# A change to a kernel

A Trainium2 kernel in raw Bass. Each change is traced through the code before it is run; then its result is given, and at the end why.

## The inputs

From the reference program:

~~~python
D_MODEL = 1024
BATCH = 1
SEQ = 256
DEPTH = 2
CTX_LEN = 256
GRID_W = 64
CHUNK = 64
CONV_W = 5
EPS = 1e-6
SSD_HEAD_DIM = 64
SSD_INNER = D_MODEL
SSD_HEADS = SSD_INNER // SSD_HEAD_DIM
SSD_GROUPS = 2
SSD_STATE = 128
SSD_CONV_DIM = SSD_INNER + 2 * SSD_GROUPS * SSD_STATE
GLA_HEADS = 4
GLA_KEY = D_MODEL // 2
GLA_VAL = D_MODEL
GLA_DK = GLA_KEY // GLA_HEADS
GLA_DV = GLA_VAL // GLA_HEADS
GLA_GATE_RANK = 16
GLA_GATE_NORM = 16.0
GDN_DK = 128
GDN_DV = 128
GDN_QK_HEADS = D_MODEL // GDN_DK
GDN_V_HEADS = 2 * GDN_QK_HEADS
GDN_KEY = GDN_QK_HEADS * GDN_DK
GDN_VAL = GDN_V_HEADS * GDN_DV
GDN_CONV_DIM = 2 * GDN_KEY + GDN_VAL
D_FF = ((8 * D_MODEL + 3 * 256 - 1) // (3 * 256)) * 256
EV_SPLITS = (SSD_INNER, SSD_CONV_DIM, SSD_HEADS, SSD_HEADS,
             GLA_KEY, GLA_KEY, GLA_VAL, GLA_VAL, GLA_GATE_RANK, GLA_GATE_RANK)
EV_IN = sum(EV_SPLITS)
EV_OUT = SSD_INNER + GLA_VAL
OD_IN = sum(OD_SPLITS)
OD_OUT = GDN_VAL
~~~

The reference program's inputs, by name, type and shape:

~~~text
x: float32 [1, 256, 1024]
c: float32 [1, 1024]
ctx: float32 [1, 256, 1024]
c_ctx: float32 [1024]
mod_w: float32 [2, 1024, 6144]
mod_b: float32 [2, 6144]
norm_mix: float32 [2, 1024]
norm_ffn: float32 [2, 1024]
ffn_w1: float32 [2, 1024, 2816]
ffn_w3: float32 [2, 1024, 2816]
ffn_w2: float32 [2, 2816, 1024]
ev_w_in: float32 [1, 1024, 5696]
ssd_conv_w: float32 [1, 5, 1536]
ssd_conv_b: float32 [1, 1536]
ssd_dt_bias: float32 [1, 2, 16]
ssd_a_log: float32 [1, 2, 16]
ssd_d: float32 [1, 16]
ssd_norm: float32 [1, 1024]
gla_gate_w: float32 [1, 2, 16, 512]
gla_gate_b: float32 [1, 2, 512]
gla_norm: float32 [1, 256]
ev_w_out: float32 [1, 2048, 1024]
od_w_in: float32 [1, 1024, 6208]
gdn_conv_w: float32 [1, 5, 4096]
gdn_dt_bias: float32 [1, 2, 16]
gdn_a_log: float32 [1, 2, 16]
gdn_norm: float32 [1, 128]
od_w_out: float32 [1, 2048, 1024]
final_norm: float32 [1024]
~~~

## The kernel

This version passes the check below. Parts that the changes do not touch are left out, as marked.

~~~python
from contextlib import ExitStack
import numpy as np
import concourse.bass as bass
from concourse import mybir
P = 128
F32 = mybir.dt.float32
ALU = mybir.AluOpType
ACT = mybir.ActivationFunctionType
AX_X = mybir.AxisListType.X
D = 1024
KC = D // P
CTX = 256
LAT = 256
T = CTX + LAT
TT = T // P
# ... lines 16 to 20 left out
D_FF = ((8 * D + 3 * 256 - 1) // (3 * 256)) * 256
FC = D_FF // P
SSD_H = 16
SSD_P = 64
SSD_G = 2
GHP = SSD_H // SSD_G * SSD_P
GLA_H = 4
GLA_DK = 128
GLA_DV = 256
GLA_NORM = 16.0
RANK = 16
# ... lines 32 to 35 left out
CB = 256
RING = 3
LEV = 7
XBC_T = (D + 2 * SSD_G * P) // P
# ... lines 40 to 45 left out
    at = 0
# ... lines 47 to 53 left out
ROWV = {"dtb0": 0, "alog0": 32, "dskip": 64, "dtb1": 80, "alog1": 112}
NROW = 144
CI = {"ident": 0, "ones": 1, "le": 2, "ge": 3, "gt": 4, "lt": 5, "lvl0": 6, "lvl1": 14, "msk0": 22, "msk1": 30, "pick": 38}
NCONST = 39
LOG_EXP, SILU = 6, 18
# ... lines 59 to 88 left out
    near = near_masks()
# ... lines 90 to 117 left out
LATE_AT = {("xbc", 0): (0,), ("xbc", 1): (1,), ("xbc", 2): (2,), ("xbc", 3): (3,), ("xbc", 4): (4,), ("xbc", 5): (5,),
# ... lines 119 to 130 stand in the diff
        self.stages = {}
# ... lines 132 to 135 left out
        self.seven = {}
        self.down = {}
    def block(self, stage, cols, kc, outs_end, group_of=None):
        if outs_end == "z":
            self.n_z += 2
            release = ("z", self.n_z)
        elif outs_end in ("up", "down"):
            release = (outs_end, group_of)
        elif outs_end is None:
            self.n_rows += 1
            release = ("rows", self.n_rows)
        elif outs_end:
            self.n_out += outs_end
            release = ("done", self.n_out)
        else:
            self.n_used += 1
            release = ("used", self.n_used)
        self.blocks.append((cols, kc, release))
        return len(self.blocks) - 1
    def stage(self, name, pieces):
        groups = []
        for parts, outs in pieces:
            first = self.n_out
            ids = [self.block(name, cols, kc, outs if i == len(parts) - 1 else 0)
                   for i, (cols, kc) in enumerate(parts)]
            groups.append((ids, first))
        self.stages[name] = groups
def make_plan():
    p = Plan()
    def sevens(name):
        for j in range(*SEVENS[name]):
            p.seven[name, j] = p.block(name, CB, KC, "up", (name, j))
# ... lines 168 to 170 left out
    def layer_tail(i):
        downs(f"out{i}")
        p.stage(f"ff{i}", [([(CB, KC)], 2)] * PLAIN[i])
        sevens(f"up{i}")
        downs(f"dn{i}")
# ... lines 176 to 183 stand in the diff
    p.late = []
    p.stage("mod0", [([(2 * CB, KC // 2)] * 2, 1)] * MOD_FIRST)
    with_late("xbc", XBC_T // 2)
# ... lines 187 to 203 left out
        part = mat[r0:r0 + kc * P, c0:c0 + cols].reshape(kc, P, cols).transpose(1, 0, 2)
# ... lines 205 to 274 left out
def backbone(nc, x_in, w_in, cols_in, rows_in, gate_in, const_in, out):
    plan = make_plan()
    ctx = ExitStack()
    with ctx:
        def sb(name, shape):
            name += "_sb"
            return ctx.enter_context(nc.sbuf_tensor(name, shape, F32))
        def sem(name):
            return ctx.enter_context(nc.semaphore(name))
        xT = sb("xT", [P, KC, T])
        hT = sb("hT", [P, KC, T])
# ... lines 286 to 297 left out
        ws = sb("ws", [P, 9216])
        arena = sb("arena", [P, 20480])
        extra = sb("extra", [P, 3072])
        psum = ctx.enter_context(nc.psum_tensor("psum", [P, 8, 512], F32))
# ... lines 302 to 305 left out
        def cl(name, i=0, n=1):
            return cols[:, COLS[name][0] + i:COLS[name][0] + i + n]
        def area(where, start, *dims):
            n = int(np.prod(dims))
            a = where[:, start:start + n]
            assert start + n <= where.shape[1], (start, dims)
            names = "abcd"[:len(dims)]
            if len(dims) == 1:
                return a
            kw = {names[i]: dims[i] for i in range(len(dims) - 1)}
            return a.rearrange(f"p ({' '.join(names)}) -> p {' '.join(names)}", **kw)
# ... lines 317 to 319 left out
        row_bc = small[:, 0:NROW]
# ... lines 321 to 326 left out
        tmp128 = area(small, 896, TT, 32)
# ... lines 328 to 335 left out
        mixT = area(arena, 0, 16, T)
        sides = area(arena, FC * T, 4, 4, CTX)
        first_copy, second_copy, fourth_copy, gate_near, gate_far, up_near, up_far = (ws[:, 512 + CTX * n:512 + CTX * (n + 1)] for n in range(7))
        weight_sums = area(ws, 2304, 2, 4, 4 * P)
        hidden_sums = [area(where, at, HALF_FC, CTX) for where, at in ((extra, 0), (arena, FC * T + 4 * KC // 2 * CTX), (ws, 6400))]
        UP_COPIES = (first_copy, second_copy, fourth_copy)
        UP_SUMS = [weight_sums[:, n] for n in range(2)]
# ... lines 343 to 345 left out
        OUT_SIDES = [[[area(arena, at, 4, CTX) for at in ats] for ats in two]
                     for two in (((18432, 19456, 10240), (12288, 13312, 14336)), ((8192, 9216, 10240), (11264, 12288, 13312)))]
        z0 = area(arena, 0, TT, D)
        x0 = area(arena, 8192, TT, D)
        y0 = area(arena, 12288, TT, D)
# ... lines 351 to 361 left out
        KEYS_AFTER = 2048
        q0 = area(arena, 4096, TT, GLA_H, P)
        k0 = area(arena, 4096 + KEYS_AFTER, TT, GLA_H, P)
        v0 = area(arena, 8192, TT, D)
        r0 = area(arena, 12288, TT, D)
# ... lines 367 to 381 left out
        gate = extra[0:2 * RANK + 1, 2048:3072]
# ... lines 383 to 477 left out
            return ty, ab, 2 * s + ab, ty * 4 + 2 * s + ab
# ... lines 479 to 487 stand in the diff
        def unit_weights(stage, j):
            n = plan.seven[stage, j]
            return n, ring[:, (n - FIRST) % RING, :].rearrange("p (k c m n) -> p k c m n", k=2, c=4, m=2)
        def unit_sums(stage, j):
# ... lines 492 to 497 stand in the diff
            return divmod(k, len(DOWN_PAIRS[stage]))
        def down_block(stage, k):
            n, part = plan.down[stage][k], down_part(stage, k)[1]
# ... lines 501 to 507 left out
        def down_products(stage, k, bank=4):
# ... lines 509 to 524 left out
        def done_at(stage, g, tiles=0):
# ... lines 526 to 529 left out
        def half_width(a, i):
            return a[:, 0:(2 - i) * P].rearrange("p (s l) -> p s l", l=P)
# ... lines 532 to 556 left out
        s_done = sem("gemm_done")
        s_drained = [sem(f"bank_drained{i}") for i in range(4)]
        s_out = sem("stored")
        s_gate = sem("gate_loaded")
        s_mod1 = [sem(f"mod1_weights_ready{i}") for i in range(2)]
        steps = {e: sem(f"{e}_step") for e in ("act", "dve", "pool")}
        S = {n: sem(n) for n in """
            ab_ln ab_raw beta c_ready decay dt_ln dt_raw edge edge_sums eps_set final_ready gk
            gk_ln gk_raw gl_ready gla_att gla_exp gla_far gla_kdec gla_lv gla_masked gla_near gla_out
            gla_qk gla_scores gla_taken gla_zeroed h_ready hidden k_tok k_tok1 k_tr k_tr1 l2_ln l2_mul l2_rs
            l2_sq l2_sum merged gated_last mix_rs mix_transposed mixed banks_zeroed mod_columns mod_copied mod_rows mod_taken mod1_used rows_copied rows_spread rs scaled
            square square_used ssd_bc ssd_diag ssd_dt ssd_exp ssd_masked ssd_p ssd_pair ssd_r ssd_seg ssd_summed ssd_x ssd_y
# ... lines 569 to 573 left out
        s_x = sem("stream_loaded")
# ... lines 575 to 579 left out
        def up_counts():
            made, copied, added = [], [], []
            for stage, (first, end) in SEVENS.items():
                gated = stage.startswith("up")
                made += [("p1", stage, first), ("p2", stage, first)]
                copied.append(("p1", stage, first))
                for j in range(first, end):
                    made += [("p6", stage, j), ("p7", stage, j)]
                    made += [("p2", stage, j)] if j > first else []
# ... lines 589 to 598 stand in the diff
            return [{name: n + 1 for n, name in enumerate(names)} for names in (made, copied, added)]
        U = {n: sem(f"up_{n}") for n in "products copies adds sums sides".split()}
        W = {n: sem(f"down_{n}") for n in "products sums paired copied added".split()}
        PRODUCT, COPY, ADD = up_counts()
        block = ctx.enter_context(nc.Block())
        def drained(eng, b):
            eng.wait_ge(s_drained[b % 4], b // 4 + 1)
        def in_order(eng, steps):
            counts = {}
            def own(ins, s):
                counts[id(s)] = counts.get(id(s), 0) + 1
                eng.wait_ge(s, counts[id(s)])
            def link(ins):
                own(ins.then_inc(steps, 1), steps)
            return link, own
        def out_of(stage, g, f=0):
            return plan.stages[stage][g][1] + f
        CONVS = {"xbc": dict(tiles=XBC_T, n_tr=10, q_tiles=0, w="conv_w0"),
                 "qkv": dict(tiles=32, n_tr=32, q_tiles=8, w="conv_w1")}
# ... lines 618 to 631 left out
        NORM_AT = {"mix0": (0, 0), "ffn0": (1, 16), "mix1": (2, 32), "ffn1": (3, 48), "fin": (4, 56)}
# ... lines 633 to 636 left out
        def _(sp):
            consts = const_in.rearrange("p (a b) -> p a b", b=P)
            out1 = plan.down["out1"][0]
            sp.dma_start(cols[:, :], cols_in).then_inc(s_in, 16)
            sp.dma_start(rows[:, :], rows_in).then_inc(s_in, 16)
            sp.dma_start(const[:, 0:6, :], consts[:, 0:6, :]).then_inc(s_in, 16)
            sp.dma_start(const[:, NCONST - 1:NCONST, :], consts[:, NCONST - 1:NCONST, :]).then_inc(s_in, 16)
            for n, (ncol, kc, release) in enumerate(plan.blocks):
# ... lines 645 to 650 stand in the diff
                    sp.dma_start(const[:, 6:NCONST - 1, :], consts[:, 6:NCONST - 1, :]).then_inc(s_levels, 16)
                if n == out1:
                    sp.wait_ge(s_done, out_of("z1", 7) + 1)
# ... lines 654 to 675 left out
        def _(pe):
            def mm(o, l, r, start=True, stop=True, **kw):
                return nc.tensor.matmul(o, l, r, start=start, stop=stop, **kw)
# ... lines 679 to 705 left out
            def between(stage, g):
                if stage == "qk0" and g == 0:
                    turn_dt()
                for half in LATE_AT.get((stage, g), ()):
                    late_half(half)
# ... lines 711 to 765 left out
            def gemm_tok(stage, g, tiles, begun=0):
                ids, first = plan.stages[stage][g]
                w = slot(ids[0], CB, KC)
                block_ready(ids[0])
                for f in range(begun, len(tiles) // 2):
                    bank_free(first + f)
                    for jj in range(2):
                        for c in range(KC):
                            j = tiles[2 * f + jj]
                            o = psum[:, (first + f) % 4, jj * CB:(jj + 1) * CB]
                            if stage == "z1":
                                last = paired_mm(o, c, j, w[:, c, :])
                            else:
                                last = mm(o, hT[:, c, j * P:(j + 1) * P], w[:, c, :], start=(c == 0), stop=(c == KC - 1))
                    last.then_inc(s_done, 1)
                    if f == 0 and stage != "v0":
                        between(stage, g)
# ... lines 783 to 859 left out
            def conv_stage(stage):
# ... lines 861 to 878 left out
                if first < end:
                    for g in range(max(first - 2, 0), first):
# ... lines 881 to 888 stand in the diff
                for t in (info["tiles"] - 2, info["tiles"] - 1):
                    transpose_conv(stage, t)
            def transpose_conv(stage, t):
# ... lines 892 to 895 left out
                dest = conv_dest(stage, t)
# ... lines 897 to 916 left out
                pe.wait_ge(conv_sems["xbc"]["tr_taken"], 10)
# ... lines 918 to 976 left out
# ... lines 977 to 985 stand in the diff
# ... lines 986 to 1047 left out
            def gates(j):
                if j > 0:
                    pe.wait_ge(S["gk"], j)
                for d in DIRS:
                    last = mm(psum[:, 4 + d, :], glT[:, j * P:(j + 1) * P], gate[:, d * 512:(d + 1) * 512])
                last.then_inc(S["gk_raw"], 1)
            def key_tokens(h):
                if h - 1 > 0:
                    pe.wait_ge(S["k_tok"], h - 1)
                for j in range(TT):
                    last = nc.tensor.transpose(psum[:, 6 + h % 2, j * P:(j + 1) * P], k0[:, j, h], ident)
                last.then_inc(S["k_tr"], 1)
            def gla():
# ... lines 1061 to 1069 stand in the diff
                    c = cms(f"lvl{d}", 8)
# ... lines 1071 to 1165 left out
            def downs(stage, tag, meanwhile=None):
                i = int(stage[-1])
                parts = len(DOWN_PAIRS[stage])
                def tokens(q, member, u):
                    return token_halves(down_tokens(stage, q)[member], i)[u]
                for k in range(parts * (D // CB)):
# ... lines 1172 to 1210 left out
                    else:
# ... lines 1212 to 1218 left out
                        if part == 0 and g > 0:
                            pe.wait_ge(W["added"], done_at(stage, g))
                        product(b3, b3_at // CTX, True, raw_weights(1, 0), lambda q: tokens(q, 1, 0)).then_inc(W["products"], 1)
                    if k == 0 and meanwhile:
                        meanwhile()
# ... lines 1224 to 1234 stand in the diff
                    return last
                def raw_tokens(k, u):
                    return lambda c: token_halves(hT[:, 4 * k + c, i * CTX:T], i)[u]
# ... lines 1238 to 1503 left out
            pe.wait_ge(S["c_ready"], 1)
# ... lines 1505 to 1529 stand in the diff
                transpose_mix("gla", o0, 8, TT)
                pe.wait_ge(S["mixed"], 16)
# ... lines 1532 to 1545 left out
        def _(act):
            link, own = in_order(act, steps["act"])
            def f(o, i, func, **kw):
                return nc.scalar.activation(o, i, func, **kw)
            def load_tables(n):
                nc.scalar.add_instruction(mybir.InstLoadActFuncSet(name=nc.get_next_instruction_name(), ins=[], outs=[], act_func_set_id=n))
# ... lines 1552 to 1556 left out
            def late_copy(q):
                act.wait_ge(S["late_rows"], q + 1)
                if q > 0:
                    act.wait_ge(S["late_columns"], q)
                own(f(late_row, psum[:, 4, :], ACT.Copy).then_inc(S["late_copied"], 1), S["late_copied"])
# ... lines 1562 to 1664 left out
            def log1p_exp_neg_abs(o, i, s):
                link(f(o, i, ACT.Abs))
                link(f(o, o, ACT.Exp, scale=-1.0))
                own(f(o, o, ACT.Ln, bias=1.0).then_inc(s, 1), s)
# ... lines 1669 to 1703 left out
            def gate_logs(j):
                act.wait_ge(S["gk_raw"], j + 1)
                if j > 0:
                    act.wait_ge(S["gk"], j)
                log1p_exp_neg_abs(gtmp.rearrange("p (a b) -> p a b", a=2), psum[:, 4:6, :], S["gk_ln"])
            def mixed(tag, n_tiles, at, scale, dest, width):
                for t in range(n_tiles):
# ... lines 1711 to 1739 stand in the diff
# ... lines 1740 to 1797 left out
            def ffn(i):
# ... lines 1799 to 1806 left out
                stage, width = f"up{i}", slice(0, (2 - i) * P)
                first_copied(stage, PLAIN[i])
                for j in range(PLAIN[i], FC):
# ... lines 1810 to 1812 left out
                    own(f(gate_near[:, width], gate_near[:, width], ACT.Silu).then_inc(U["copies"], 1), U["copies"])
                    if j + 1 < FC:
                        first_copied(stage, j + 1)
                    act.wait_ge(U["products"], PRODUCT["p3", stage, j])
# ... lines 1817 to 1823 stand in the diff
                    act.wait_ge(U["adds"], ADD["near", stage, j - 1])
                copied(stage, j, SEVEN_HOMES[stage][2][0])
            def second_copied(stage, j):
                act.wait_ge(U["products"], PRODUCT["p6", stage, j])
                if j > SEVENS[stage][0]:
                    act.wait_ge(U["adds"], ADD["up_near", stage, j - 1])
                copied(stage, j, SEVEN_HOMES[stage][2][1])
# ... lines 1831 to 1836 stand in the diff
                act.wait_ge(W["products"], down_products(stage, k, 1))
                if g > 0:
                    act.wait_ge(W["added"], done_at(stage, g))
# ... lines 1840 to 2019 left out
            for i in range(2):
                b = out_of("small0", 0, i)
                half = slice(i * CTX, (i + 1) * CTX)
                act.wait_ge(s_done, b + 1)
                f(glT[0:2 * RANK, half], psum[0:2 * RANK, b % 4, 0:CTX], ACT.Copy)
                f(dtT[:, half], psum[32:64, b % 4, 0:CTX], ACT.Copy).then_inc(s_drained[b % 4], 1)
# ... lines 2026 to 2035 stand in the diff
            norm("ffn0")
            ffn(0)
# ... lines 2038 to 2041 left out
            for p in range(8):
                act.wait_ge(S["mix_transposed"], MIX_AT["gdn"][0] + p + 1)
                own(f(mixT1[:, 2 * p:2 * p + 2, :].rearrange("p a b -> p (a b)"), psum[:, 6 + p % 2, :], ACT.Copy,
                      scale=cl("gdn_norm")).then_inc(S["mixed"], 1), S["mixed"])
# ... lines 2046 to 2049 left out
        def _(dve):
            link, own = in_order(dve, steps["dve"])
            V = nc.vector
            def tt(o, a, b, op):
                return V.tensor_tensor(o, a, b, op)
            def stt(o, a, sc, b, op0, op1):
                return V.scalar_tensor_tensor(out=o, in0=a, scalar=sc, in1=b, op0=op0, op1=op1)
            def ts(o, a, s1, s2, op0, op1=None):
                return V.tensor_scalar(o, a, s1, s2, op0, op1) if op1 else V.tensor_scalar(o, a, s1, None, op0)
# ... lines 2059 to 2075 left out
            def late_taken(q):
                at = 4 * (MOD_FIRST + q)
                dve.wait_ge(S["late_columns"], q + 1)
                m = mod[:, 0, at:at + 4]
                link(V.tensor_reduce(m, four_rows(5), AX_X, ALU.add))
                own(tt(m, m, bc(cl("mod_b", at, 4), 2, 2), ALU.add).then_inc(S["late_taken"], 1), S["late_taken"])
# ... lines 2082 to 2108 left out
            def conv_stage(stage):
# ... lines 2110 to 2142 left out
                def besides(t):
# ... lines 2144 to 2149 left out
                    if stage == "qkv" and t == 6:
                        dve.wait_ge(S["edge"], 2)
# ... lines 2152 to 2157 stand in the diff
                    if stage == "qkv" and t >= 20 and t % 2 == 0:
                        l2_taken(t // 2 - 10)
                    besides(t)
                for g in range(first, end):
                    near_bank, far_bank = SEVEN_BANKS[stage][2], SEVEN_BANKS[stage][1]
                    one, two, four = (half_width(a, 0) for a in SEVEN_HOMES[stage][2])
# ... lines 2164 to 2180 left out
                    l2_taken(7)
# ... lines 2182 to 2192 stand in the diff
                        own(tt(g_mask[:, d, g], psum[:, g, :].rearrange("p (a b) -> p a b", a=TT), bc(upto_incl[d], 1, TT), ALU.mult).then_inc(S["ssd_masked"], 1), S["ssd_masked"])
# ... lines 2194 to 2245 left out
                accumulate(15)
# ... lines 2247 to 2252 stand in the diff
                    y = y0[:, :, t * P:(t + 1) * P]
                    own(tt(y, y, bc(group_rs[:, :, t // 4], 2, P), ALU.mult).then_inc(S["merged"], 1), S["merged"])
            def gate_taken(j):
# ... lines 2256 to 2268 stand in the diff
                    d, k, h0, j = pair_at(p)
# ... lines 2270 to 2299 left out
                def attention(p):
                    d, k, h0, j = pair_at(p)
                    dve.wait_ge(S["gla_scores"], p + 1)
                    near, n = near_tile[j % 2], tiles_done(p)
# ... lines 2304 to 2307 left out
                    else:
                        if n > 0:
                            dve.wait_ge(S["gla_att"], n)
                        own(V.tensor_reduce(near_sum, near.rearrange("p h (l c) -> p h c l", c=32), AX_X, ALU.add).then_inc(S["gla_near"], 1), S["gla_near"])
                    if k < 3:
# ... lines 2313 to 2321 stand in the diff
                for p in range(16):
# ... lines 2323 to 2329 left out
                taken(15)
# ... lines 2331 to 2336 stand in the diff
                        o = o0[:, j, h * GLA_DV:(h + 1) * GLA_DV]
                        ins = stt(o, o, stat[:, j * 4 + h:j * 4 + h + 1], r0[:, j, h * GLA_DV:(h + 1) * GLA_DV], ALU.mult, ALU.mult)
# ... lines 2339 to 2342 left out
            def out_sums(i):
# ... lines 2344 to 2348 left out
                t1, t2, t4 = (OUT_SIDES[i][0][n][:, :, 0:(2 - i) * P].rearrange("p c (s l) -> p c s l", l=P) for n in range(3))
# ... lines 2350 to 2352 left out
            def out_begun(i):
# ... lines 2354 to 2357 left out
                for q in range(4, 8):
# ... lines 2359 to 2393 stand in the diff
                    dve.wait_ge(U["copies"], COPY["p1", stage, j])
                    own(tt(gate_near[:, width], first_copy[:, width], psum[:, 7, width], ALU.add).then_inc(U["adds"], 1), U["adds"])
                    dve.wait_ge(U["products"], PRODUCT["p7", stage, j])
# ... lines 2397 to 2424 left out
            def down_taken(stage, g):
# ... lines 2426 to 2428 left out
                width = slice(0, (2 - i) * P)
                second = slice(CTX, CTX + (2 - i) * P)
                own_half = slice(half, half + (2 - i) * P)
                (c11, c12), (c21, c22) = (token_halves(a[:, 0:T - i * CTX], i) for a in down_out)
                def half_of(bank, part):
# ... lines 2434 to 2439 stand in the diff
                            x = x.rearrange("p (r w) -> p r w", w=GRID_W)
                            y = y.rearrange("p (w r) -> p r w", r=ROWS)
                        ins = stt(x, y, mod[:, i, at + t, s:s + 1], x, ALU.mult, ALU.add)
                    own(ins.then_inc(W["added"], 1), W["added"])
# ... lines 2444 to 2456 left out
            def downs(stage, begun=1):
                parts = len(DOWN_PAIRS[stage])
                for k in range(parts * (D // CB)):
                    if k + 1 >= begun and k + 1 < parts * (D // CB):
                        down_added_weights(stage, k + 1)
                    if k % parts == parts - 1:
# ... lines 2463 to 2470 stand in the diff
                    dve.wait_ge(s_done, b + 1)
                    tt(hidden[:, t, lo:T], gate_act[:, lo:T], psum[:, b % 4, lo:T], ALU.mult).then_inc(s_drained[b % 4], 1)
                    dve.wait_ge(s_drained[b % 4], b // 4 + 1)
# ... lines 2474 to 2603 left out
            own(copy(row_bc, psum[:, 7, 0:NROW]).then_inc(S["rows_copied"], 1), S["rows_copied"])
            modulation0()
# ... lines 2606 to 2617 stand in the diff
            norm("ffn0")
            ffn(0)
# ... lines 2620 to 2652 left out
            def tt(o, a, b):
                return G_.tensor_tensor(o, a, b, ALU.mult)
# ... lines 2655 to 2665 left out
            pool.wait_ge(conv_sems["xbc"]["tr_taken"], 10)
# ... lines 2667 to 2744 left out
    xT = np.concatenate([w["ctx"][0], w["x"][0]]).T.reshape(KC, P, T).transpose(1, 0, 2).reshape(P, -1)
# ... lines 2746 to 2755 left out
~~~

## The check

Each version is built for the chip and then run in the instruction-level simulator with its race detector on. The run must end, and the outputs must be finite and agree with the reference within bounds. A version can fail by a data race, a semaphore race, a deadlock, NaN or inf, wrong values, a read of memory that it has not written, or a refusal by the build. The simulator fills memory that was never written with NaN and refuses most reads of bytes that still belong to an earlier tile. The race detector takes semaphore waits and drains, with what follows from them, as order. Queue order serves between TensorE's matmuls and transposes, except in the row-tile case below; on another engine it does not order a compute instruction's write after an earlier compute instruction's read, whatever the distance. It also counts as data races, when nothing orders them, two engines on one PSUM bank and 32-partition quadrant, reads included; two matmuls from different row tiles of one tiling mode into one bank and quadrant; and two Pool instructions in which different Q7 cores both read or both write the same 16 partitions, the cores being counted from each operand's start partition. A wait on an engine's compute instruction covers its earlier compute instructions. Most reads of SBUF or PSUM bytes last written under another tensor's name are refused, padding included.

## Change 1, to the kernel above

~~~diff
--- before.py
+++ after.py
@@ -119,12 +119,13 @@
            ("small0", 0): (6,), ("qk0", 0): (7,), ("qk0", 1): (8,), ("qk0", 2): (9,), ("v0", 3): (10, 11),
            ("r0", 0): (12,), ("r0", 1): (13,), ("r0", 2): (14,), ("r0", 3): (15,)}
 PLAIN = (1, 1)
-SEVENS = {"up0": (PLAIN[0], FC), "up1": (PLAIN[1], FC)}
+SEVENS = {"qk0": (0, 4), "v0": (1, 4), "r0": (0, 4), "up0": (PLAIN[0], FC), "up1": (PLAIN[1], FC)}
 HALF_FC = FC // 2
 DOWN_PAIRS = {"out0": (4, 4), "dn0": (4, 4, HALF_FC - 8), "out1": (4, 4), "dn1": (4, 4, HALF_FC - 8)}
 DOWN_AT = {name: sum(len(DOWN_PAIRS[n]) for n in list(DOWN_PAIRS)[:k]) * (D // CB) for k, name in enumerate(DOWN_PAIRS)}
 PAIRED_AT = {"out0": 0, "dn0": 4, "out1": 4 + HALF_FC, "dn1": 8 + HALF_FC}
-SIDES_AT = {"out0": 0, "up0": 4, "out1": 5, "up1": 9}
+SIDES_AT = {"qk0": 0, "v0": 0, "r0": 0, "out0": 1, "up0": 5, "out1": 6, "up1": 10}
+TOKENS_DOWN = ("v0", "r0")
 class Plan:
     def __init__(self):
         self.blocks = []
@@ -176,8 +177,11 @@
     def with_late(name, n):
         groups = []
         for g in range(n):
-            p.stage(name, [([(CB, KC)], 2)])
-            groups += p.stages[name]
+            if name in SEVENS and g >= SEVENS[name][0]:
+                p.seven[name, g] = p.block(name, CB, KC, "up", (name, g))
+            else:
+                p.stage(name, [([(CB, KC)], 2)])
+                groups += p.stages[name]
             for half in LATE_AT.get((name, g), ()):
                 p.late.append(p.block("late", 2 * CB, KC // 2, None if half % 2 else 0))
         p.stages[name] = groups
@@ -479,9 +483,13 @@
         def batch(b):
             s, ty = b // 2, b % 2
             return s, ty, ty * 4 + 2 * s
-        SEVEN_HOMES = {"up0": (sides, UP_SUMS, UP_COPIES), "up1": (sides, UP_SUMS, UP_COPIES)}
-        SEVEN_BANKS = {"up0": ((4, 6), 5, 7), "up1": ((4, 6), 5, 7)}
-        LATENTS_ONLY = {"up0": 0, "up1": 1}
+        HEAD_SIDES = xT[:, :, :].rearrange("p a b -> p (a b)").rearrange("p (n c l) -> p n c l", n=4, c=4)
+        HEAD_SUMS = [area(ws, at, 4, 4 * P) for at in (4096, 6144)]
+        HEAD_COPIES = [ws[:, 8192 + CTX * n:8192 + CTX * (n + 1)] for n in range(3)]
+        HEAD = (HEAD_SIDES, HEAD_SUMS, HEAD_COPIES)
+        SEVEN_HOMES = {"qk0": HEAD, "v0": HEAD, "r0": HEAD, "up0": (sides, UP_SUMS, UP_COPIES), "up1": (sides, UP_SUMS, UP_COPIES)}
+        SEVEN_BANKS = {"qk0": ((2, 0), 1, 3), "v0": ((0, 2), 3, 1), "r0": ((0, 2), 3, 1), "up0": ((4, 6), 5, 7), "up1": ((4, 6), 5, 7)}
+        LATENTS_ONLY = {"qk0": 0, "v0": 0, "r0": 0, "up0": 0, "up1": 1}
         UNITS = [(stage, j) for stage in SEVENS for j in range(*SEVENS[stage])]
         def unit_no(stage, j):
             return UNITS.index((stage, j))
@@ -492,6 +500,19 @@
             return SEVEN_HOMES[stage][1][unit_no(stage, j) % 2]
         def unit_bank(stage, j):
             return SEVEN_BANKS[stage][0][unit_no(stage, j) % 2]
+        def unit_dests(stage, j):
+            quarters = {}
+            for m in range(2):
+                t = 2 * j + m
+                if stage == "qk0":
+                    a = q0[:, :, t] if t < 4 else k0[:, :, t - 4]
+                else:
+                    a = (v0 if stage == "v0" else r0)[:, :, t * P:(t + 1) * P]
+                a = a.rearrange("p (s u) x -> p u s x", u=2)
+                quarters[m, 0], quarters[m, 1] = a[:, 0], a[:, 1]
+            return quarters[0, 0], quarters[0, 1], quarters[1, 1], quarters[1, 0]
+        def unit_scale(stage, j):
+            return GLA_DK ** -0.5 if stage == "qk0" and j < 2 else 1.0
         def raw_halves(tile):
             return [raw[:, tile, :, PAD + P * u:PAD + P * (u + 1)] for u in range(2)]
         def down_part(stage, k):
@@ -589,10 +610,16 @@
                     made.append(("p5", stage, j))
                     made += [("p1", stage, j + 1)] if j + 1 < end else []
                     made += [("p3", stage, j), ("p4", stage, j)]
-                    copied += [("u2", stage, j), ("u4", stage, j)]
+                    copied.append(("u2", stage, j))
+                    copied += [("up_near", stage, j - 1)] if stage == "r0" and j > first else []
+                    copied.append(("u4", stage, j))
                     copied += [("near", stage, j)] if gated else []
                     copied += [("p1", stage, j + 1)] if j + 1 < end else []
+                    copied += [("near", stage, j)] if stage == "r0" else []
                     copied.append(("far", stage, j))
+                    copied += [("up_far", stage, j)] if stage == "r0" else []
+                copied += [("up_near", stage, end - 1)] if stage == "r0" else []
+                for j in range(first, end):
                     added += [("near", stage, j), ("up_far", stage, j)]
                     added += [("far", stage, j)] if gated else []
                     added.append(("up_near", stage, j))
@@ -645,6 +672,9 @@
                 if n == plan.stages["ff0"][0][0][0]:
                     sp.wait_ge(S["gla_taken"], 16)
                     sp.dma_start(gdn_mask, consts[:, NCONST:, :]).then_inc(s_masks, 16)
+                if n == plan.stages["mod1"][1][0][1]:
+                    sp.wait_ge(U["products"], PRODUCT["p4", "r0", 3])
+                    sp.dma_start(xT[:, :, :], x_in.rearrange("p (a b) -> p a b", b=T)).then_inc(s_x, 16)
                 if n == 0:
                     sp.dma_start(xT[:, :, :], x_in.rearrange("p (a b) -> p a b", b=T)).then_inc(s_x, 16)
                 if n == plan.stages["xbc"][3][0][0]:
@@ -881,8 +911,7 @@
                         for f in range(2):
                             drained(pe, out_of(stage, g, f))
                     sevens(stage, turned)
-                    pe.wait_ge(U["copies"], COPY["far", stage, end - 1])
-                    pe.wait_ge(U["adds"], ADD["up_near", stage, end - 1])
+                    units_taken(stage)
                 if stage == "qkv":
                     gemm_tok("z1", 0, (2, 3))
                     l2_sums(7)
@@ -977,9 +1006,7 @@
             def ssd():
                 late_columns(4)
                 edges(0)
-                for g in (2, 3):
-                    for i in range(2):
-                        drained(pe, out_of("qk0", g, i))
+                units_taken("qk0")
                 for g in range(SSD_G):
                     for j in range(TT):
                         last = mm(psum[:, g, j * P:(j + 1) * P], bT[:, g, j * P:(j + 1) * P], cT[:, g, j * P:(j + 1) * P])
@@ -1061,9 +1088,7 @@
                 pe.wait_ge(s_levels, 16)
                 pe.wait_ge(S["late_taken"], LATE)
                 pe.wait_ge(S["k_tok"], GLA_H)
-                for g in (2, 3):
-                    for i in range(2):
-                        drained(pe, out_of("r0", g, i))
+                units_taken("r0")
                 pe.wait_ge(S["gla_zeroed"], 1)
                 def near_levels(p, hh):
                     d, k, h, j = pair_at(p)
@@ -1224,11 +1249,21 @@
                 norm_total(tag)
                 if tag != "fin":
                     keep_clock(4)
+            def units_taken(stage):
+                last = SEVENS[stage][1] - 1
+                pe.wait_ge(U["copies"], COPY["far", stage, last])
+                pe.wait_ge(U["adds"], ADD["up_near", stage, last])
             def sevens(stage, after=None):
                 first, end = SEVENS[stage]
                 i = LATENTS_ONLY[stage]
                 spread, far_bank, near_bank = SEVEN_HOMES[stage][0], *SEVEN_BANKS[stage][1:]
                 def product(bank, weights, tokens, start=True):
+                    if stage in TOKENS_DOWN:
+                        for s in range(2):
+                            for c in range(4):
+                                last = mm(psum[:, bank, s * P:(s + 1) * P], tokens(c)[:, s, :], weights(c), start=start and s + c == 0, stop=c == 3,
+                                          skip_group_check=not start or s == 1)
+                        return last
                     for c in range(4):
                         last = mm(half_width(psum[:, bank, :], i), weights(c), tokens(c), start=start and c == 0, stop=c == 3,
                                   skip_group_check=not start)
@@ -1505,25 +1540,37 @@
             modulation0()
             conv_stage("xbc")
             small0()
-            for g in range(4):
-                gemm("qk0", g, lambda c: hT[:, c, :], KC)
+            drained(pe, out_of("xbc", XBC_T // 2 - 1, 0))
+            drained(pe, out_of("xbc", XBC_T // 2 - 1, 1))
+            drained(pe, out_of("small0", 0, 0))
+            drained(pe, out_of("small0", 0, 1))
+            sevens("qk0", lambda g: between("qk0", g))
             ssd()
             pe.wait_ge(s_gate, 16)
             pe.wait_ge(S["gl_ready"], 1)
             pe.wait_ge(S["ssd_exp"], 16)
             pe.wait_ge(S["z_taken"], 8)
-            for g in range(4):
-                gates(g)
-                if g == 1:
-                    pe.wait_ge(S["ssd_y"], 16)
-                gemm_tok("v0", g, (0, 1, 2, 3), 1 if g == 0 else 0)
+            gates(0)
+            gemm_tok("v0", 0, (0, 1, 2, 3), 1)
+            gates(1)
+            pe.wait_ge(S["ssd_y"], 16)
+            drained(pe, out_of("v0", 0, 0))
+            drained(pe, out_of("v0", 0, 1))
+            def next_gates(g):
+                if g < 3:
+                    gates(g + 1)
+            sevens("v0", next_gates)
             pe.wait_ge(S["gk"], TT)
             between("v0", 3)
             transpose_mix("ssd", y0, 8, TT)
             pe.wait_ge(S["mixed"], 8)
-            for g in range(4):
-                key_tokens(g)
-                gemm_tok("r0", g, (0, 1, 2, 3))
+            units_taken("v0")
+            key_tokens(0)
+            def next_keys(g):
+                between("r0", g)
+                if g < 3:
+                    key_tokens(g + 1)
+            sevens("r0", next_keys)
             late_columns(LATE - 1)
             gla()
             def gla_transposes():
@@ -1711,29 +1758,35 @@
                     act.wait_ge(S["mix_transposed"], MIX_AT[tag][0] + t + 1)
                     own(f(dest[:, at + t, :], psum[:, 6 + t % 2, 0:width], ACT.Copy, scale=scale(t)).then_inc(S["mixed"], 1), S["mixed"])
             def keys_and_queries():
-                for t in range(8):
-                    if t in (1, 5):
-                        late_copy(3 + t // 4)
-                    b = out_of("qk0", t // 2, t % 2)
+                first_copied("qk0", 0)
+                for g in range(4):
+                    unit_copied("qk0", g)
+                    if g % 2 == 0:
+                        late_copy(3 + g // 2)
+                    if g == 0:
+                        load_tables(LOG_EXP)
+                        act.wait_ge(S["dt_raw"], 1)
+                        log1p_exp_neg_abs(tmp128, dt, S["dt_ln"])
+                        act.dma_start(gate, gate_in).then_inc(s_gate, 16)
+            def gla():
+                for i in range(2):
+                    b = out_of("v0", 0, i)
                     act.wait_ge(s_done, b + 1)
-                    f(q0[:, :, t] if t < 4 else k0[:, :, t - 4], psum[:, b % 4, :].rearrange("p (a b) -> p a b", b=P),
-                      ACT.Copy, scale=GLA_DK ** -0.5 if t < 4 else 1.0).then_inc(s_drained[b % 4], 1)
+                    f(v0[:, 2 * i:2 * i + 2, 0:CB], psum[:, b % 4, :].rearrange("p (a b) -> p a b", a=2), ACT.Copy).then_inc(s_drained[b % 4], 1)
                     act.wait_ge(s_drained[b % 4], b // 4 + 1)
-            def gla():
-                for stage, dest, func in (("v0", v0, ACT.Copy), ("r0", r0, ACT.Silu)):
-                    if stage == "r0":
-                        late_copy(5)
-                        mixed("ssd", 8, 0, lambda t: cl("ssd_norm", t), mixT, T)
-                    for g in range(4):
-                        if stage == "v0" and g > 0:
-                            gate_logs(g)
-                        for i in range(2):
-                            if stage == "r0" and g % 2 == 1 and i == 1:
-                                late_copy(6 + g // 2)
-                            b = out_of(stage, g, i)
-                            act.wait_ge(s_done, b + 1)
-                            f(dest[:, 2 * i:2 * i + 2, g * CB:(g + 1) * CB], psum[:, b % 4, :].rearrange("p (a b) -> p a b", a=2), func).then_inc(s_drained[b % 4], 1)
-                            act.wait_ge(s_drained[b % 4], b // 4 + 1)
+                gate_logs(1)
+                first_copied("v0", 1)
+                for g in range(1, 4):
+                    unit_copied("v0", g)
+                    if g < 3:
+                        gate_logs(g + 1)
+                late_copy(5)
+                mixed("ssd", 8, 0, lambda t: cl("ssd_norm", t), mixT, T)
+                first_copied("r0", 0)
+                for g in range(4):
+                    unit_copied("r0", g)
+                    if g % 2 == 1:
+                        late_copy(6 + g // 2)
                 def square_sums(p):
                     act.wait_ge(S["gla_taken"], p + 1)
                     d, k, h0, j = pair_at(p)
@@ -1817,7 +1870,7 @@
                     own(f(gate_far[:, width], psum[:, unit_bank(stage, j), width], ACT.Silu).then_inc(U["copies"], 1), U["copies"])
             def copied(stage, j, to):
                 width = slice(0, (2 - LATENTS_ONLY[stage]) * P)
-                own(f(to[:, width], psum[:, unit_bank(stage, j), width], ACT.Copy).then_inc(U["copies"], 1), U["copies"])
+                own(f(to[:, width], psum[:, unit_bank(stage, j), width], ACT.Copy, scale=unit_scale(stage, j)).then_inc(U["copies"], 1), U["copies"])
             def first_copied(stage, j):
                 act.wait_ge(U["products"], PRODUCT["p1", stage, j])
                 if j > SEVENS[stage][0]:
@@ -1831,6 +1884,26 @@
             def fourth_copied(stage, j):
                 act.wait_ge(U["products"], PRODUCT["p5", stage, j])
                 copied(stage, j, SEVEN_HOMES[stage][2][2])
+            def unit_copied(stage, j):
+                near, far, up_far, up_near = unit_dests(stage, j)
+                func = ACT.Silu if stage == "r0" else ACT.Copy
+                second_copied(stage, j)
+                if stage == "r0" and j > 0:
+                    gated(j - 1, "up_near", unit_dests(stage, j - 1)[3])
+                fourth_copied(stage, j)
+                if j + 1 < SEVENS[stage][1]:
+                    first_copied(stage, j + 1)
+                if stage == "r0":
+                    gated(j, "near", near)
+                act.wait_ge(U["products"], PRODUCT["p3", stage, j])
+                own(f(far, half_width(psum[:, unit_bank(stage, j), :], 0), func, scale=unit_scale(stage, j)).then_inc(U["copies"], 1), U["copies"])
+                if stage == "r0":
+                    gated(j, "up_far", up_far)
+                    if j == 3:
+                        gated(j, "up_near", up_near)
+            def gated(j, part, a):
+                act.wait_ge(U["adds"], ADD[part, "r0", j])
+                own(f(a, a, ACT.Silu).then_inc(U["copies"], 1), U["copies"])
             def down_copies(stage, g):
                 width = slice(0, (2 - int(stage[-1])) * P)
                 k = (g + 1) * len(DOWN_PAIRS[stage]) - 1
@@ -2026,10 +2099,6 @@
                 act.wait_ge(s_drained[b % 4], b // 4 + 1)
             own(f(stat[:, 0:1], stat[:, 0:1], ACT.Copy).then_inc(S["gl_ready"], 1), S["gl_ready"])
             own(f(stat[:, 1:2], stat[:, 1:2], ACT.Copy).then_inc(S["dt_copied"], 1), S["dt_copied"])
-            load_tables(LOG_EXP)
-            act.wait_ge(S["dt_raw"], 1)
-            log1p_exp_neg_abs(tmp128, dt, S["dt_ln"])
-            act.dma_start(gate, gate_in).then_inc(s_gate, 16)
             keys_and_queries()
             ssd()
             gla()
@@ -2152,6 +2221,8 @@
                         own(ts(neg_eg, eg, -1.0, None, ALU.mult).then_inc(S["neg_eg"], 1), S["neg_eg"])
                     if stage == "xbc" and t in (6, 9):
                         late_taken(t // 9)
+                    if stage == "xbc" and t == 2:
+                        token_sums(HEAD_SIDES, "mix0", 0, 1)
                 for t in range(2 * first):
                     drained(dve, out_of(stage, t // 2, t % 2))
                     taps(t)
@@ -2182,11 +2253,7 @@
                 evac(info["tiles"] - 2)
                 evac(info["tiles"] - 1)
             def ssd():
-                for h in range(SSD_H):
-                    sl = slice(h * SSD_P, (h + 1) * SSD_P)
-                    link(ts(y0[:, :, sl], x0[:, :, sl], row_bc[:, ROWV["dskip"] + h:ROWV["dskip"] + h + 1], None, ALU.mult))
-                for q in (3, 4):
-                    late_taken(q)
+                late_taken(4)
                 dve.wait_ge(S["ssd_bc"], 1)
                 for g in range(SSD_G):
                     for d in DIRS:
@@ -2247,6 +2314,8 @@
                 dve.wait_ge(S["z_ready"], 1)
                 own(tt(y0, y0, z0, ALU.mult).then_inc(S["summed"], 1), S["summed"])
                 gate_taken(0)
+                added_weights("v0", 1)
+                added_weights("v0", 2)
                 dve.wait_ge(S["mix_rs"], 1)
                 group_rs = area(stat, 0, TT, SSD_G)
                 for t in range(8):
@@ -2256,13 +2325,30 @@
                 dve.wait_ge(S["gk_ln"], j + 1)
                 own(stt(gk[:, j], psum[:, 4:6, :], 0.0, gtmp.rearrange("p (a b) -> p a b", a=2), ALU.min, ALU.subtract).then_inc(S["gk"], 1), S["gk"])
             def gla():
-                for j in range(1, TT):
-                    gate_taken(j)
-                for h in range(GLA_H):
+                def key_taken(h):
                     dve.wait_ge(S["k_tr"], h + 1)
                     own(copy(k_tok0[:, :, h * P:(h + 1) * P], psum[:, 6 + h % 2, :].rearrange("p (a b) -> p a b", a=TT)).then_inc(S["k_tok"], 1), S["k_tok"])
-                    if h in (0, 2):
-                        late_taken(5 + h // 2)
+                gate_taken(1)
+                unit_added("v0", 1)
+                gate_taken(2)
+                added_weights("v0", 3)
+                unit_added("v0", 2)
+                gate_taken(3)
+                added_weights("r0", 0)
+                unit_added("v0", 3)
+                key_taken(0)
+                added_weights("r0", 1)
+                unit_added("r0", 0)
+                late_taken(5)
+                key_taken(1)
+                added_weights("r0", 2)
+                unit_added("r0", 1)
+                key_taken(2)
+                added_weights("r0", 3)
+                unit_added("r0", 2)
+                late_taken(6)
+                key_taken(3)
+                unit_added("r0", 3)
                 late_taken(7)
                 ffn_gain(0)
                 def weigh(p):
@@ -2313,9 +2399,6 @@
                         kd = kdec0[:, p % 3]
                         dve.wait_ge(S["gla_exp"], LEVEL_UNITS * (p + 1))
                         own(tt(kd, kd, k_tok0[:, j, h0 * P:(h0 + 2) * P], ALU.mult).then_inc(S["gla_kdec"], 1), S["gla_kdec"])
-                for g in (2, 3):
-                    for i in range(2):
-                        drained(dve, out_of("r0", g, i))
                 own(V.memset(psum[:, 1, :], 0.0).then_inc(S["gla_zeroed"], 1), S["gla_zeroed"])
                 dve.wait_ge(s_levels, 16)
                 weigh(0)
@@ -2331,6 +2414,7 @@
                 mix_gain(1)
                 own(copy(stat[:, 30:31], stat[:, 30:31]).then_inc(S["summed"], 1), S["summed"])
                 out_sums(0)
+                dve.wait_ge(U["copies"], COPY["up_near", "r0", 3])
                 dve.wait_ge(S["mix_rs"], 2)
                 for h in range(GLA_H):
                     for j in range(TT):
@@ -2359,35 +2443,52 @@
                     dve.wait_ge(S["mixed"], (8 + q + 1, 16 + (8 + q % 4 + 4) // 2 + 1)[i])
                     pair_sums(stage, q)
                 downs(stage, 2)
-            def token_sums(i):
+            def token_sums(spread, tag, i, made):
                 lo = i * CTX
-                dve.wait_ge(S["h_ready"], NORM_AT[f"ffn{i}"][1] + KC * (2 - i))
+                dve.wait_ge(S["h_ready"], NORM_AT[tag][1] + KC * (2 - i))
                 halves_ = hT[:, :, lo:T].rearrange("p (k c) (s u l) -> p k u c s l", k=2, u=2, l=P)
                 b11, b12, b21, b22 = (halves_[:, k, u] for k in range(2) for u in range(2))
-                t1, t2, t3, t4 = (sides[:, n, :, 0:(2 - i) * P].rearrange("p c (s l) -> p c s l", l=P) for n in range(4))
+                t1, t2, t3, t4 = (spread[:, n, :, 0:(2 - i) * P].rearrange("p c (s l) -> p c s l", l=P) for n in range(4))
                 link(tt(t1, b12, b11, ALU.subtract))
                 link(tt(t2, b22, t1, ALU.subtract))
                 tt(t3, b22, b12, ALU.subtract)
                 tt(t4, b21, t2, ALU.subtract).then_inc(U["sides"], 1)
-                dve.wait_ge(U["sides"], SIDES_AT[f"up{i}"] + 1)
-            def added_weights(i, j):
-                stage = f"up{i}"
+                dve.wait_ge(U["sides"], made)
+            def added_weights(stage, j):
                 block, a = unit_weights(stage, j)
                 s1, s2, s3, s4 = (unit_sums(stage, j)[:, m, :].rearrange("p (c n) -> p c n", n=P) for m in range(4))
                 dve.wait_ge(s_w[(block - FIRST) % RING], 16 * ((block - FIRST) // RING + 1))
-                if j > PLAIN[i] + 1:
+                if j > SEVENS[stage][0] + 1:
                     dve.wait_ge(U["products"], PRODUCT["p4", stage, j - 2])
                 link(tt(s1, a[:, 0, :, 1, :], a[:, 1, :, 1, :], ALU.add))
                 link(tt(s2, s1, a[:, 0, :, 0, :], ALU.subtract))
                 tt(s3, a[:, 0, :, 0, :], a[:, 0, :, 1, :], ALU.subtract)
                 tt(s4, a[:, 1, :, 0, :], s2, ALU.subtract).then_inc(U["sums"], 1)
                 dve.wait_ge(U["sums"], unit_no(stage, j) + 1)
+            def unit_added(stage, j):
+                near, far, up_far, up_near = unit_dests(stage, j)
+                one, two, four = (half_width(a, 0) for a in SEVEN_HOMES[stage][2])
+                near_bank, far_bank = (half_width(psum[:, SEVEN_BANKS[stage][n], :], 0) for n in (2, 1))
+                def added(out, bank, copied):
+                    if stage == "qk0":
+                        ins = stt(out, bank, unit_scale(stage, j), copied, ALU.mult, ALU.add)
+                    else:
+                        ins = tt(out, copied, bank, ALU.add)
+                    own(ins.then_inc(U["adds"], 1), U["adds"])
+                dve.wait_ge(U["products"], PRODUCT["p2", stage, j])
+                dve.wait_ge(U["copies"], COPY["p1", stage, j])
+                added(near, near_bank, one)
+                dve.wait_ge(U["products"], PRODUCT["p7", stage, j])
+                dve.wait_ge(U["copies"], COPY["u4", stage, j])
+                added(up_far, far_bank, four)
+                dve.wait_ge(U["products"], PRODUCT["p4", stage, j])
+                added(up_near, far_bank, two)
             def up(i):
                 stage, width = f"up{i}", slice(0, (2 - i) * P)
                 for j in range(PLAIN[i], FC):
                     near, far = token_halves(hidden[:, j, i * CTX:T], i)
                     if j + 1 < FC:
-                        added_weights(i, j + 1)
+                        added_weights(stage, j + 1)
                     else:
                         down_added_weights(f"dn{i}", 0)
                     dve.wait_ge(U["products"], PRODUCT["p2", stage, j])
@@ -2434,6 +2535,8 @@
                     return psum[:, bank, part].rearrange("p (s l) -> p s l", l=P)
                 def added(t, out):
                     at = 16 if stage.startswith("out") else 40
+                    if stage == "out0" and t == 1:
+                        dve.wait_ge(s_x, 32)
                     for s in range(i, 2):
                         x, y = xT[:, t, seg(s)], out[:, (s - i) * CTX:(s - i + 1) * CTX]
                         if stage == "out1":
@@ -2463,8 +2566,8 @@
                         down_taken(stage, k // parts)
             def ffn(i):
                 lo = i * CTX
-                token_sums(i)
-                added_weights(i, PLAIN[i])
+                token_sums(sides, f"ffn{i}", i, SIDES_AT[f"up{i}"] + 1)
+                added_weights(f"up{i}", PLAIN[i])
                 for t in range(PLAIN[i]):
                     drained(dve, out_of(f"ff{i}", t, 0))
                     b = out_of(f"ff{i}", t, 1)
@@ -2606,12 +2709,27 @@
             link(V.memset(glT[2 * RANK:2 * RANK + 1, :], 1.0))
             norm("mix0")
             conv_stage("xbc")
+            def skips(heads):
+                for h in heads:
+                    sl = slice(h * SSD_P, (h + 1) * SSD_P)
+                    link(ts(y0[:, :, sl], x0[:, :, sl], row_bc[:, ROWV["dskip"] + h:ROWV["dskip"] + h + 1], None, ALU.mult))
+            added_weights("qk0", 0)
             late_taken(2)
+            added_weights("qk0", 1)
+            unit_added("qk0", 0)
             dve.wait_ge(S["dt_turned"], 1)
             own(tt(dt, psum[:, 7, 0:128].rearrange("p (a b) -> p a b", a=TT), bc(row_bc[:, 0:32], 1, TT), ALU.add).then_inc(S["dt_raw"], 1), S["dt_raw"])
+            added_weights("qk0", 2)
             dve.wait_ge(S["dt_ln"], 1)
             link(stt(dt, dt, 0.0, tmp128, ALU.max, ALU.add))
             own(stt(da, dt, -1.0, bc(a_exp[:, 0:32], 1, TT), ALU.mult, ALU.mult).then_inc(S["decay"], 1), S["decay"])
+            unit_added("qk0", 1)
+            skips(range(8))
+            added_weights("qk0", 3)
+            unit_added("qk0", 2)
+            late_taken(3)
+            skips(range(8, SSD_H))
+            unit_added("qk0", 3)
             ssd()
             gla()
             out_begun(0)
~~~

### Trace

1. The diff in order.
   - `SEVENS` gains qk0 (0..3), v0 (1..3), r0 (0..3); `SIDES_AT` is renumbered.
   - `with_late` turns those groups into "up" blocks.
   - Homes, banks and destinations are added: sides in `xT`, sums in `ws` 4096..8191, copies in `ws` 8192..8959, banks 0..3.
   - `up_counts` gains r0's Silu copies.
   - SP reloads `xT` on `s_x`.
   - PE runs `sevens` for the three stages, using `units_taken` in place of `drained`.
   - ACT gets `unit_copied` and `gated`.
   - DVE gets `unit_added`, a generalised `added_weights` and `token_sums`, a split `skips`, and interleaved orders in `gla` and the main body.

2. Sizes. `xT` holds 8·512 = 4096 columns, and the sides are 4·4·256 = 4096. Each of `HEAD_SUMS` is 4·512 = 2048, so 4096..6143 and 6144..8191. The copies end at 8960, below 9216. All are in bounds. Other users of `ws` at that time are on lines left out.

3. Do the copy counts match ACT's order? For r0, unit j lists u2, up_near j-1, u4, p1 j+1, near, far, up_far, and up_near 3 at the end. `unit_copied` issues `second_copied`, `gated(j - 1, "up_near", ...)`, `fourth_copied`, `first_copied(stage, j + 1)`, near, far, up_far, and up_near when `j == 3`. These agree for j = 0, 2 and 3. qk0 and v0 give u2, u4, p1 j+1, far, which agrees too. The adds run near, up_far, up_near on both sides.

4. Are the sums reused safely across stages? Unit numbers are qk0 0-3, v0 4-6, r0 7-10. v0 1 (unit 4, parity 0) follows qk0 2, and DVE has already waited for p4 of qk0 3. r0 0 (unit 7, parity 1) follows v0 2, whose p4 was waited for in `unit_added("v0", 2)`. r0 1 (unit 8) follows v0 3 in the same way. No overwrite of live sums is found.

5. Destinations. v0 lies over `x0` (both at 8192). The `skips` reads end before `unit_added("qk0", 3)`, and `units_taken("qk0")` on PE orders later work after them. r0 lies over `y0` (both at 12288); PE waits for `S["mixed"]` at 8 before any r0 product, and both writers wait for r0 products. These are ordered.

6. The `xT` refill waits for p4 of r0 3, so PE's reads of the sides are over. The consumer waits only `if stage == "out0" and t == 1`. Whether tile 1 is added before tile 0 stands on lines left out, so this stays open.

7. Next, weight slots against DVE order. A block n sits in slot `(n - FIRST) % RING` with `RING = 3`, and its arrival count is `16 * ((block - FIRST) // RING + 1)`. Each slot therefore takes every third block, and block n cannot be loaded before block n-3 is finished with.

   `with_late` appends group g, then its late halves. With `LATE_AT`, the relevant indices are: qk0 0, L7, qk0 1, L8, qk0 2, L9, qk0 3, then, after z0's four blocks, v0 0, v0 1, v0 2, v0 3, L10, L11, then r0 0, L12, r0 1, L13, and so on.

8. First trips. `added_weights("qk0", 1)` stands before `unit_added("qk0", 0)`. Its block reuses the slot three back: L7, qk0 0, then L6. L6 is consumed before the qk0 units. qk0 2 reuses L7's slot, and L7 is consumed by `between("qk0", 0)`; qk0 3 reuses L8's. Neither needs a unit that DVE still owes.

9. Middle trip. `added_weights("v0", 3)` stands before `unit_added("v0", 2)`. The block three back is v0 0, which PE consumes in the plain `gemm_tok`. That closes it.

10. The stage boundary. DVE's order is:
    `gate_taken(3)`, `added_weights("r0", 0)`, `unit_added("v0", 3)`.
    With v0 3 at index m, L10 is m+1, L11 is m+2 and r0 0 is m+3. Since m+3 is congruent to m modulo 3, r0 0 goes into v0 3's slot. Any further block between the two stages would only make the previous occupant a later one.

    `added_weights` waits on `s_w[(block - FIRST) % RING]` for r0 0's arrival. That load must follow the last use of v0 3's raw weights, released under `("up", ("v0", 3))`. PE's last product of a unit is p4, by `made += [("p3", stage, j), ("p4", stage, j)]`.

11. Can PE finish p4 of v0 3 while DVE is parked there? In `unit_added`, up_far reads the far bank after p7: `added(up_far, far_bank, four)`. up_near reads the same bank after p4: `added(up_near, far_bank, two)`. For v0 that is bank 3 both times.

    p4 therefore writes a bank that DVE must already have read for up_far. The Trainium skill's PSUM page says TensorE writing and VectorE reading one bank and quadrant at once is an error, so PE needs the up_far add of the same unit first. PE's own wait stands on lines left out, but without it the same bank would be raced in up0.

12. Following the cycle with values. DVE has done `unit_added("v0", 2)` and sits in `added_weights("r0", 0)`. PE issues p6, p7, p2, p5 and p3 of v0 3: sums exist from `added_weights("v0", 3)`, and the near and far banks were emptied by unit 2. PE then needs ADD up_far of v0 3, which is in `unit_added("v0", 3)`, behind DVE's current wait. SP holds r0 0's load until v0 3 is released by p4. L10 and L11 are also used only after `sevens("v0", next_gates)`, in `between("v0", 3)`. So DVE waits for SP, SP for PE, and PE for DVE.

13. Does another engine break it? ACT supplies u4 and far for v0 3, both fed by products already made, and writes no adds. An early load by SP would overwrite weights that p4 still reads. Nothing breaks the cycle.

14. The same question within r0. r0 1 has L11 three back, r0 2 has L12 and r0 3 has L13. All are late halves that PE consumes without the unit DVE still owes. Only the v0-to-r0 boundary, with two late halves between, lands on the unit still in progress.

15. Weighing. The cycle at v0 3 does not depend on timing: slot arithmetic and DVE program order fix it on every schedule. The `t == 1` wait would be met only later, in out0. The forecast is a hang in layer 0's gated attention, before r0's first product. The remaining doubt is PE's unprinted wait before p4; without that wait, bank 3 would be raced instead.

Verdict before the run: it deadlocks (chance of passing: 6 in 100).

### Result

The version deadlocked.

~~~text
DeadlockException: Deadlock detected!
simulate(): machine quiescent with 42 timeline(s) still parked — deadlock:
  core 0 I-126: parked on SemWait { wait: SyncWait { sync_type: semaphore, id: 245, ant_name: Some("up_products"), wait_mode: sem_ge_imm, wait_value: Some(49), wait_reg: None }, receive_overhead_ns: 0 }
  core 0 I-13345: parked on SemWait { wait: SyncWait { sync_type: semaphore, id: 102, ant_name: Some("weights_ready1"), wait_mode: sem_ge_imm, wait_value: Some(176), wait_reg: None }, receive_overhead_ns: 7 }
  core 0 I-1542: parked on SemWait { wait: SyncWait { sync_type: semaphore, id: 247, ant_name: Some("up_adds"), wait_mode: sem_ge_imm, wait_value: Some(20), wait_reg: None }, receive_overhead_ns: 29 }
[cut]
~~~

## Trying a fix

Steps 10 to 12 found this. Seven products a unit make 49 p4 of v0 3; three adds a unit make 20 its up_far. I-13345, at weights_ready1 176, is likely DVE awaiting r0 0, I-126 likely SP, I-1542 likely PE. The v0 3 adds must precede DVE's weight wait.

~~~diff
--- before.py
+++ after.py
@@ -2335,6 +2335,6 @@
                 unit_added("v0", 2)
                 gate_taken(3)
+                unit_added("v0", 3)
                 added_weights("r0", 0)
-                unit_added("v0", 3)
                 key_taken(0)
                 added_weights("r0", 1)
~~~

DVE now delivers add 20, so p4 can run, release the slot and let r0 0 load. Its sums overwrite those of v0 2, whose p4 was already awaited. Within r0, each weight load waits at most for a unit whose adds DVE has already made. No count changes. What the hang hid remains untested: the Silu order in r0, the late columns, the `xT` refill behind `t == 1`, and users of `ws` on left-out lines. Chance of passing: 80 in 100.

The patched version passed the check.

The pass confirms that DVE's order at the v0-to-r0 boundary was the fault, and that the order hid no second failure that this check finds; no chip run was made. The swap cures the cycle, and the change otherwise stands whole. It gives up preparing r0 0's sums ahead of v0 3's additions. The message names no engine. The swap moves DVE's lines alone, so it bears out DVE's part; that the other two waits are SP's and PE's rests on the counts, since those lines are left out. No other printed place needs the same swap.

## Why change 1 failed

The deciding rule is the code's own slot arithmetic and program order: an engine that waits for a block must first have done all that the release of the slot's previous block needs from it. Before the change v0 and r0 were plain `gemm_tok` stages. PE waited for their blocks, and DVE waited for no weights between their units. A chip would hang too, since the waits are real semaphores (not run).

The trace in hindsight. The forecast was right. Steps 10 to 12 decided it. Steps 11 and 12 inferred PE's wait before p4 from the bank rule, since its lines are left out; the `up_adds` wait at 20 settles that doubt. Step 6 left the `xT` wait at `t == 1` open; the patched version keeps that line and passes, so it did not fail there.

To carry over. When weight preparation for the next stage is moved ahead of the current unit's additions, count how many blocks the new block lies after the current unit's, late halves included. SP loads the blocks in order, so at a distance of the ring size or more the load waits for that unit's slot, directly or behind an earlier load. If the unit's remaining products need those additions, the order is a cycle.
